# A change to a kernel

A Trainium2 kernel in raw Bass. Each change is traced through the code before it is run; then its result is given, and at the end why.

## The inputs

From the reference program:

~~~python
D_MODEL = 1024
BATCH = 1
SEQ = 1024
DEPTH = 1
DEC_BATCH = 8
DEC_SEQ = 4
PAST_LEN = 2048
PAGE_SIZE = 128
D_MIX = D_MODEL
D_A = D_MIX // 2
N_BLK_A = 8
BLK_W_A = D_A // N_BLK_A
CONV_W = 4
RG_C = 8.0
D_B = D_MIX - D_A
HEAD_DIM = 64
N_HEADS_B = D_B // HEAD_DIM
DILATED_CFG = ((128, 1), (512, 4), (2048, 16))
WIN_MAX = max(w for w, _ in DILATED_CFG)
Q_BLK = 128
ROPE_THETA = 10000.0
N_GROUPS = 4
N_EXP_PER_GROUP = 4
N_EXPERTS = N_GROUPS * N_EXP_PER_GROUP
TOP_K_INNER = 2
D_EXPERT = 512
DN_ALPHA = (2.0 * DEPTH) ** 0.25
DN_BETA = (8.0 * DEPTH) ** -0.25
LN_EPS = 1e-5
NEG_INF = -1e30
kernel_name = "hymba_rglru_dilated_hmoe_step"
F32 = jnp.float32
~~~

The reference program's inputs, by name, type and shape:

~~~text
x_prompt: float32 [1, 1024, 1024]
x_sample: float32 [8, 4, 1024]
state_conv: float32 [8, 3, 512]
state_rglru: float32 [8, 512]
cache_win_k: float32 [8, 2048, 8, 64]
cache_win_v: float32 [8, 2048, 8, 64]
c_prompt: float32 [1, 1024]
c_sample: float32 [8, 1024]
w_ada: float32 [1024, 6144]
b_ada: float32 [6144]
w_in: float32 [1024, 2560]
conv_w: float32 [4, 512]
conv_b: float32 [512]
w_rg_a: float32 [8, 64, 64]
b_rg_a: float32 [8, 64]
w_rg_x: float32 [8, 64, 64]
b_rg_x: float32 [8, 64]
rg_lambda: float32 [512]
g_norm_a: float32 [512]
g_norm_b: float32 [512]
w_out: float32 [1024, 1024]
ln1_g: float32 [1024]
ln1_b: float32 [1024]
w_router_group: float32 [1024, 4]
b_router_group: float32 [4]
w_router_expert: float32 [4, 1024, 4]
b_router_expert: float32 [4, 4]
w_exp_gate: float32 [16, 1024, 512]
w_exp_up: float32 [16, 1024, 512]
w_exp_down: float32 [16, 512, 1024]
ln2_g: float32 [1024]
ln2_b: float32 [1024]
~~~

## The kernel

This version passes the check below. Parts that the changes do not touch are left out, as marked.

~~~python
import math
from contextlib import ExitStack
import numpy as np
import concourse.bass as bass
from concourse import mybir
F32 = mybir.dt.float32
F32R = mybir.dt.float32r
I32 = mybir.dt.int32
ALU = mybir.AluOpType
ACT = mybir.ActivationFunctionType
X = mybir.AxisListType.X
P = 128
D = 1024
KD = D // P
SEQ = 1024
NT = SEQ // P
B = 8
TS = 4
NS = B * TS
TOK = SEQ + NS
DA = 512
CT = DA // P
DB = 512
H = 8
HD = 64
PAIRS = H // 2
PAST = 2048
# ... lines 28 to 32 left out
NE = 16
NG = 4
# ... lines 35 to 41 left out
NEAR = 512
FARM = (PAST - NEAR) // 16
SKEYS = NEAR + TS * FARM + NS
# ... lines 45 to 48 left out
class Sem:
    def __init__(self, sem, unit=1, credit=0):
        self.sem, self.unit, self.credit = sem, unit, credit
    def at(self, events):
        value = (events + self.credit) * self.unit
        assert not isinstance(value, int) or value > 0, "no wait is needed here"
        return value
# ... lines 56 to 74 left out
def block_semaphores(nc, ctx):
    taken = []
    def new(name):
        taken.append(nc.alloc_semaphore(name))
# ... lines 79 to 84 left out
def program(nc, a, out, dram):
    ctx = ExitStack()
    with ctx:
        def alloc(c):
            return lambda name, shape, dt=F32: c.enter_context(nc.sbuf_tensor(name, shape, dt))
        sb = alloc(ctx)
        ident = sb("ident", [P, P])
        cols = sb("cols", [P, 40])
# ... lines 93 to 98 stand in the diff
            at_a = aligned(nc.sbuf_base)
            gelu_in = sbl("gelu_in", [P, CT, TOK])
            ssq = sbl("ssq", [P, NT + 1, CT])
            logits = sbl("logits", [P, NT + 1, NG + NE])
            with ExitStack() as c2:
# ... lines 104 to 107 left out
                at_v = aligned(nc.sbuf_base)
                v = sb2("v", [P, NT + 1, DB])
                front(nc, a, out, dram, ident, cols, silu, gelu_in, ssq, qT, kT, v, at_q, at_v, s_cache)
                at_b = aligned(nc.sbuf_base)
                ybT = sb2("ybT", [P, PAIRS, TOK])
                at_r = aligned(nc.sbuf_base)
                ring0 = {"at": at_r, "slots": sb2("ring0", [P, 4, 4, DB]),
                         "wo": nc.alloc_sbuf_tensor_at("wo_early", [P, 4, D], F32, offset=at_r + 2 * 16 * DB)}
                attention(nc, a, out, dram, ident, silu, qT, kT, v, ybT, ring0, s_ring0)
# ... lines 117 to 123 stand in the diff
                    "w": sb4("w12", [P, 2, NT + 1]),
                    "slot": sb4("slot_i", [P, 2, NT + 1], I32),
                    "expert": sb4("expert_i", [1, SLOT_TILES], I32),
# ... lines 127 to 130 left out
                with ExitStack() as c5:
                    sb5 = alloc(c5)
                    new_sem = block_semaphores(nc, c5)
                    ew = {
# ... lines 135 to 137 left out
                        "s_gate": Sem(new_sem("e_wgate"), 16),
                        "s_up": Sem(new_sem("e_wup"), 16),
# ... lines 140 to 146 stand in the diff
    CH = TOK // 3
    RING, RAW = 6, 2
    PIECE = 4 * P * KD
# ... lines 150 to 152 left out
    NTT = NT + 1
# ... lines 154 to 163 left out
    with ExitStack() as ctx:
# ... lines 165 to 168 left out
        S = lambda n, unit=1: Sem(new_sem(n), unit)
# ... lines 170 to 173 left out
        wh = sb("n_wh", [P, RING, 1024], F32R)
        at_wl = aligned(nc.sbuf_base)
        wl = sb("n_wl", [P, RING, 1024], F32R)
# ... lines 177 to 193 left out
        xt = [place(f"n_xt{i}", [P, D], at_v + i * 4 * D) for i in range(4)]
# ... lines 195 to 199 left out
        rows = place("rows", [40, P], at_wl + 5 * PIECE + 3072)
        mod = place("mod", [P, 2, HALF], at_wl + 3 * PIECE)
        slot = lambda i: at_q + 4 * TOK * i
# ... lines 203 to 214 left out
        s_rows = S("n_rows", 16)
# ... lines 216 to 271 left out
        rows_of = lambda t: P if t < NT else NS
# ... lines 273 to 278 left out
        def _(sp):
# ... lines 280 to 305 left out
            def copy_cache(n):
                b, (src, dst) = n % B, ((kc, ko), (vc, vo))[n // B]
                sp.dma_start(dst[b:b + 1, 0:PAST - TS, :], src[b:b + 1, TS:PAST, :]).then_inc(s_cache.sem, s_cache.unit)
            sp.dma_start(crow[0:1, :], a["c_prompt"]).then_inc(s_c.sem, s_c.unit)
            sp.dma_start(crow[1:NSEQ, :], a["c_sample"]).then_inc(s_c.sem, s_c.unit)
            sp.dma_start(ident[:, :], a["k_ident"]).then_inc(s_c.sem, s_c.unit)
# ... lines 312 to 332 left out
            for z in (a["conv_w"].rearrange("j (c p) -> (j c) p", p=P), a["conv_b"].rearrange("(c p) -> c p", p=P),
# ... lines 334 to 336 left out
                sp.dma_start(rows[r:r + z.shape[0], :], z).then_inc(s_rows.sem, s_rows.unit)
# ... lines 338 to 374 left out
        def _(pe):
# ... lines 376 to 399 left out
            def constants_rows():
                pe.wait_ge(s_ms.sem, s_ms.at(2))
                pe.wait_ge(s_rows.sem, s_rows.at(7))
# ... lines 403 to 535 left out
        def _(act):
            kp, vp = (out[n].rearrange("o s h d -> (o s) (h d)") for n in ("k_p", "v_p"))
            def upper(n):
                act.wait_ge(s_wr[n % RAW].sem, s_wr[n % RAW].at(n // RAW + 1))
                if n >= RING:
                    s, value = piece_done(n - RING)
                    act.wait_ge(s.sem, s.at(value))
                nc.scalar.copy(wh[:, n % RING, :], wr[:, n % RAW, :]).then_inc(s_wh.sem, s_wh.unit)
# ... lines 544 to 605 left out
            def evict_v(t):
# ... lines 607 to 616 left out
                act.dma_start(vp[t * P:(t + 1) * P, :] if t < NT else dram["v_new"], v_all[0:n, t, :]).then_inc(s_vo.sem, s_vo.unit)
            def turned_qk(m):
# ... lines 619 to 625 left out
                if m < NTT:
                    act.dma_start(kp[t * P:(t + 1) * P, :] if t < NT else dram["k_new"], rot[0:n, m % ROT, :]).then_inc(s_ko[m % ROT].sem, s_ko[m % ROT].unit)
# ... lines 628 to 644 left out
            nc.scalar.activation(sm[:, 0, :], cols[:, LM:LM + CT], ACT.Abs).then_inc(s_sm.sem, s_sm.unit)
# ... lines 646 to 703 left out
        def _(v):
            st = Steps(v, s_ch)
            def lower(n):
                v.wait_ge(s_wh.sem, s_wh.at(n + 1))
                nc.vector.tensor_tensor(wl[:, n % RING, :], wr[:, n % RAW, :], wh[:, n % RING, :], ALU.subtract).then_inc(s_wl.sem, s_wl.unit)
# ... lines 709 to 715 left out
            def constant_columns():
                v.wait_ge(s_pr.sem, s_pr.at(1))
                nc.vector.tensor_copy(cols[:, :], psX[:, 0:40]).then_inc(s_co.sem, s_co.unit)
# ... lines 719 to 876 left out
def attention(nc, a, out, dram, ident, silu, qT, kT, v_all, ybT, ring0, s_ring0):
    FIRST = 2 * D // MW
    GROUPS = (NMOD * D // MW - FIRST) // QUAD
    RING = 4
    STEPS = PAIRS * NT
    PIECES = GROUPS * KD
    assert STEPS == 2 * PIECES
    HALF = 4
    with ExitStack() as ctx:
# ... lines 886 to 888 left out
        S = lambda n, unit=1: Sem(new_sem(n), unit)
# ... lines 890 to 927 left out
        rows = [divmod(s, NT) for s in range(STEPS)]
# ... lines 929 to 937 left out
        def _(sp):
# ... lines 939 to 942 left out
            for n in range(PIECES):
                g, k = divmod(n, KD)
                if n >= RING:
                    sp.wait_ge(s_mm.sem, s_mm.at(n - RING + 1))
                at = (FIRST + QUAD * g) * MW
                sp.dma_start(wring[:, n % RING, :], w_ada[:, k, at:at + QUAD * MW]).then_inc(s_mw[n % RING].sem, s_mw[n % RING].unit)
# ... lines 949 to 952 left out
                if n % 4 == 3:
                    b = CT + n // 4
                    sp.dma_start(ov[b:b + 1, 0:PAST - TS, :], cv[b:b + 1, TS:PAST, :]).then_inc(s_cp.sem, s_cp.unit)
            for c in range(4):
                rows = a["cache_win_k"][c].rearrange("s h d -> s (h d)")[PAST - NEAR:PAST, :]
                sp.dma_start(ring0["slots"][:, c, :, :], rows.rearrange("(p i) n -> p i n", i=4)).then_inc(s_ring0[c].sem, s_ring0[c].unit)
            for dst, new in ((ok, "k_new"), (ov, "v_new")):
                sp.dma_start(dst[:, PAST - TS:PAST, :], dram[new].rearrange("(b t) n -> b t n", t=TS)).then_inc(s_cp.sem, s_cp.unit)
# ... lines 961 to 968 left out
        def _(pe):
# ... lines 970 to 992 left out
            def turn_divisor(s):
                pe.wait_ge(s_rb.sem, s_rb.at(s + 1))
                nc.tensor.transpose(psY[:, 1, :], rB[:, s % 2, :, :].rearrange("p h d -> p (h d)"), ident[:, :]).then_inc(s_rt.sem, s_rt.unit)
# ... lines 996 to 1006 left out
            def modulate(n):
                g, k = divmod(n, KD)
                pe.wait_ge(s_mw[n % RING].sem, s_mw[n % RING].at(n // RING + 1))
# ... lines 1010 to 1032 left out
        def _(v):
# ... lines 1034 to 1066 left out
            def write(s):
# ... lines 1068 to 1070 left out
                nc.vector.tensor_tensor(ybT[:, p, t * P:(t + 1) * P], psY[:, 0, :], rD[:, s % 2, :], ALU.mult).then_inc(s_y.sem, s_y.unit)
# ... lines 1072 to 1093 left out
        def _(act):
# ... lines 1095 to 1130 left out
            for g in range(GROUPS):
                act.wait_ge(s_me.sem, s_me.at(g + 1))
                for j in range(QUAD):
                    at = (FIRST + QUAD * g + j) * MW
                    act.dma_start(dram["mod"][:, at:at + MW], mod[QROWS * j:QROWS * j + NSEQ, g, :]).then_inc(s_mo.sem, s_mo.unit)
            act.wait_ge(s_mo.sem, s_mo.at(GROUPS * QUAD))
def sampling(nc, a, ident, qT, kT, v_all, ya, ybT, ssq, at_v, split, ring0, s_ring0, s_wo):
    G = B // 4
    KT_ = 8
    RING = 10
    PIECES = 8 * 2 * G
    NPC = 4 * 2 * G
    NW = 4
    with ExitStack() as ctx:
# ... lines 1145 to 1148 left out
        S = lambda n, unit=1: Sem(new_sem(n), unit)
        ring1 = sb("s_ring", [P, RING - 4, 4, DB])
# ... lines 1151 to 1175 left out
        s_ring = [*s_ring0, *(S(f"s_r{j}", 16) for j in range(4, RING))]
# ... lines 1177 to 1208 left out
        near = [P] * 4 + [FARM] * 4
        at = [0, P, 2 * P, 3 * P] + [NEAR + FARM * i for i in range(4)]
# ... lines 1211 to 1213 left out
        slot = lambda n: ring0["slots"][:, n % RING, :, :] if n % RING < 4 else ring1[:, n % RING - 4, :, :]
        k_piece = lambda g, h, c: 8 * g + 4 * h + c
        v_piece = lambda g, h, c: NPC + 8 * g + 4 * h + c
        def consumed(n):
            kind, rest = divmod(n, NPC)
            g, h, c = rest // 8, rest // 4 % 2, rest % 4
            if kind == 0:
                return s_tp, 2 * (8 * g + 4 * h + 3) + c // 2 + 1
            return s_pv, 2 * g + h + 1
        def rows_of(n):
            kind, rest = divmod(n, NPC)
            return a[("cache_win_k", "cache_win_v")[kind]][4 * (rest // 8) + rest % 4].rearrange("s h d -> s (h d)")
# ... lines 1226 to 1244 stand in the diff
            for i in range(NW):
                sp.dma_start(wo[:, i, :], w[:, CT + i, :]).then_inc(s_wo[i].sem, s_wo[i].unit)
# ... lines 1247 to 1256 left out
        def _(pe):
            def turn(u, h):
                g, i = divmod(u, KT_)
# ... lines 1260 to 1263 left out
                for cc in range(2):
                    piece = k_piece(g, i // 4, 2 * h + cc)
                    if i % 4 == 0:
                        pe.wait_ge(s_ring[piece % RING].sem, s_ring[piece % RING].at(piece // RING + 1))
                    for p in range(PAIRS):
                        last = nc.tensor.transpose(psK[:, 2 * h + cc, p, 0:n], slot(piece)[0:n, i % 4, p * P:(p + 1) * P], ident[0:n, 0:n])
                last.then_inc(s_tp.sem, s_tp.unit)
            def scores(u):
                g, i = divmod(u, KT_)
# ... lines 1273 to 1292 left out
            def turn_weights(g, r):
# ... lines 1294 to 1300 left out
                else:
                    pe.wait_ge(s_ka.sem, s_ka.at(KT_ * G))
                    pe.wait_ge(s_kd.sem, s_kd.at(KT_ * G))
# ... lines 1304 to 1306 left out
            def values(g, part):
# ... lines 1308 to 1311 left out
                for i in range(4) if part == 0 else range(4, KT_ + 1):
                    for c in range(4):
                        if i < KT_:
                            piece = v_piece(g, i // 4, c)
                            if i % 4 == 0:
                                pe.wait_ge(s_ring[piece % RING].sem, s_ring[piece % RING].at(piece // RING + 1))
# ... lines 1318 to 1335 left out
            def broadcast(x, dst):
                pe.wait_ge(s_dg.sem, s_dg.at(x + 1))
                pe.wait_ge(s_z.sem, s_z.at(3))
                if x == 1:
                    pe.wait_ge(s_ka.sem, s_ka.at(KT_ * G))
                    pe.wait_ge(s_kd.sem, s_kd.at(KT_ * G))
# ... lines 1342 to 1351 left out
            for u in range(KT_ * G):
# ... lines 1353 to 1356 left out
                if 4 <= u < KT_:
                    squares(2 * (u - 4))
                if u == KT_:
# ... lines 1360 to 1362 left out
                if KT_ + 2 <= u <= KT_ + 4:
                    turn_weights(0, u - KT_ - 2)
            scores(KT_ * G - 1)
# ... lines 1366 to 1376 left out
        def _(act):
            def evict(u):
                n = near[u % KT_]
# ... lines 1380 to 1383 left out
            def upper(x, c):
                act.wait_ge(s_ma.sem, s_ma.at(2 * CT * x + 2 * c + 2))
                if x == 0 and c == 0:
                    act.wait_ge(s_q.sem, s_q.at(1))
# ... lines 1388 to 1406 stand in the diff
                    upper(0, u - 7)
                if u == KT_ + 1:
                    act.wait_ge(s_lg.sem, s_lg.at(1))
                    nc.scalar.activation(lg[:, :], lg[:, :], ACT.Exp, scale=-1.0, bias=mn[:, 0:1], accum_out=den[:, 0:1]).then_inc(s_pr.sem, s_pr.unit)
# ... lines 1411 to 1428 stand in the diff
            def evict(u):
                n = near[u % KT_]
# ... lines 1431 to 1448 left out
            def row_sums(x):
                if x == 0:
                    st.link(nc.vector.tensor_reduce(rab[:, 0, :], ssq[:, 0:NT, :], X, ALU.add))
# ... lines 1452 to 1456 left out
            def diagonal(x):
# ... lines 1458 to 1460 left out
                nc.vector.tensor_tensor(dg[:, :, :], ident[:, :].unsqueeze(1).to_broadcast([P, NT, P]),
                                        rab[:, x, :].unsqueeze(2).to_broadcast([P, NT, P]), ALU.mult).then_inc(s_dg.sem, s_dg.unit)
            def scale(x, c, parts):
# ... lines 1464 to 1466 left out
                y = (ya, ybT)[x]
                for j, p in enumerate(parts):
                    nc.vector.tensor_tensor(y[:, c, 512 * j:512 * (j + 1)], y[:, c, 512 * j:512 * (j + 1)], p, ALU.mult).then_inc(s_ma.sem, s_ma.unit)
            def lower(x, c):
                v.wait_ge(s_hi.sem, s_hi.at(CT * x + c + 1))
                src, hi, dst = ((ya, yah, yal), (ybT, ybh, ybl))[x]
# ... lines 1473 to 1482 left out
            def add(g):
                v.wait_ge(s_y.sem, s_y.at(g + 1))
                src = psS[:, 0, 0:PAIRS * NS].rearrange("p (c n) -> p c n", c=PAIRS)
                if g == 0:
                    nc.vector.tensor_copy(ybT[:, :, SEQ:TOK], src).then_inc(s_yy.sem, s_yy.unit)
                else:
                    v.wait_ge(s_yy.sem, s_yy.at(g))
                    nc.vector.tensor_tensor(ybT[:, :, SEQ:TOK], ybT[:, :, SEQ:TOK], src, ALU.add).then_inc(s_yy.sem, s_yy.unit)
# ... lines 1491 to 1500 left out
            for u in range(KT_ * G):
# ... lines 1502 to 1506 left out
                if u == KT_:
                    row_sums(1)
                    mask(0)
                if KT_ + 1 <= u < KT_ + 1 + CT:
                    lower(0, u - KT_ - 1)
                if u == KT_ + 2:
                    turned(0, 0)
                if u == KT_ + 4:
                    turned(0, 2)
                if u == KT_ + 5:
# ... lines 1517 to 1525 left out
            add(0)
            for c in range(2, CT):
# ... lines 1528 to 1534 stand in the diff
    with ExitStack() as ctx:
        new_sem = block_semaphores(nc, ctx)
# ... lines 1537 to 1539 left out
        S = lambda n, unit=1: Sem(new_sem(n), unit)
        at_w = ring0["at"] + 2 * 16 * DB
        xt = place("x_xt", [P, 2, D], ring0["at"])
        z = place("x_z", [P, 2, D], ring0["at"] + 8 * D)
        assert aligned(nc.sbuf_base) == at_w + 4 * 4 * D
        rest = sb("x_wo_rest", [P, KD // 2, D])
        wo = lambda i: ring0["wo"][:, i, :] if i < KD // 2 else rest[:, i - KD // 2, :]
        wol = place("x_wol", [P, KD, D], at_w, F32R)
        yah, ybh, yal, ybl = (split[n] for n in ("yah", "ybh", "yal", "ybl"))
        woh = sb("x_woh", [P, KD, D], F32R)
        u2 = place("x_u2", [P, 2, D], at_v)
        u2T = place("x_u2T", [P, KD, P], at_v + 8 * D)
        zz = place("x_zz", [P, D], at_v + 12 * D)
        lt = place("x_lt", [P, P], at_v + 16 * D)
# ... lines 1554 to 1556 left out
        lng = sb("x_lng", [P, D])
        lnb = sb("x_lnb", [P, D])
# ... lines 1559 to 1562 left out
        x1 = sb("x_x1", [P, 2, D])
        ones = place("x_ones", [NS, P], at_v + 16 * D + 512)
        sqs = place("x_sqs", [P, CT, NS], at_v + 16 * D + 1024)
        rq = sb("x_rq", [NS, 2])
        dq = place("x_dq", [NS, 2, NS], at_v + 16 * D + 1536)
# ... lines 1568 to 1574 left out
        s_w = [*s_wo, *(S(f"x_w{i}", 16) for i in range(CT, KD))]
# ... lines 1576 to 1600 left out
        s_sd = S("x_sd")
        s_rs = S("x_rs")
        s_nb = S("x_nb")
# ... lines 1604 to 1609 stand in the diff
        s_l = S("x_l")
# ... lines 1611 to 1618 stand in the diff
        FEATURES = list(range(CT, KD)) + list(range(CT))
        rows_of = lambda t: P if t < NT else NS
        cols_of = lambda t: slice(t * P, t * P + rows_of(t))
# ... lines 1622 to 1625 left out
        def _(sp):
# ... lines 1627 to 1629 left out
            def load(t):
                if t >= 2:
                    sp.wait_ge(s_z.sem, s_z.at(t - 1))
# ... lines 1633 to 1639 stand in the diff
            for i in range(CT, KD):
                sp.dma_start(wo(i), w[:, FEATURES[i], :]).then_inc(s_w[i].sem, s_w[i].unit)
            prompt_mod = lambda k: modrow[0:1, names[k] * D:(names[k] + 1) * D].to_broadcast([P, D])
            sp.dma_start(mods["sc2"][:, :], prompt_mod("sc2")).then_inc(s_g[0].sem, s_g[0].unit)
            sp.dma_start(lnb[:, :], a["ln1_b"].rearrange("(o n) -> o n", o=1).to_broadcast([P, D])).then_inc(s_g[1].sem, s_g[1].unit)
            sp.dma_start(mods["sh2"][:, :], prompt_mod("sh2")).then_inc(s_g[2].sem, s_g[2].unit)
            sp.dma_start(lng[:, :], a["ln1_g"].rearrange("(o n) -> o n", o=1).to_broadcast([P, D])).then_inc(s_g[3].sem, s_g[3].unit)
            sp.dma_start(mods["gt1"][:, :], prompt_mod("gt1")).then_inc(s_gt.sem, s_gt.unit)
            load(0)
            load(1)
# ... lines 1650 to 1656 left out
                for b in range(B):
                    sp.dma_start(modq[k][TS * b:TS * (b + 1), :], modrow[1 + b:2 + b, j * D:(j + 1) * D].to_broadcast([TS, D])).then_inc(s_cq.sem, s_cq.unit)
            for t in range(NTT):
# ... lines 1660 to 1668 stand in the diff
            nc.gpsimd.memset(logits[:, NT, :], 0.0).then_inc(s_z0.sem, s_z0.unit)
            nc.gpsimd.memset(one[:, :], 1.0).then_inc(s_z0.sem, s_z0.unit)
            nc.gpsimd.memset(wr[:, :, :], 0.0).then_inc(s_z0.sem, s_z0.unit)
            nc.gpsimd.memset(ones[:, :], 1.0).then_inc(s_z0.sem, s_z0.unit)
            pool.wait_ge(s_ss.sem, s_ss.at(1))
            pool.wait_ge(s_z0.sem, s_z0.at(5))
# ... lines 1675 to 1682 stand in the diff
                nc.gpsimd.tensor_tensor(x1[0:n, par, :], z[0:n, par, :], lng[0:n, :], ALU.mult).then_inc(s_gain.sem, s_gain.unit)
                pool.wait_ge(s_gain.sem, s_gain.at(t + 1))
                nc.gpsimd.tensor_tensor(x1[0:n, par, :], x1[0:n, par, :], lnb[0:n, :], ALU.add).then_inc(s_x1.sem, s_x1.unit)
        @block.vector
        def _(v):
            st = Steps(v, s_ch)
            def lower_w(i):
                k = FEATURES[i]
                v.wait_ge(s_wh.sem, s_wh.at(i + 1))
                nc.vector.scalar_tensor_tensor(out=wol[:, i, :], in0=wo(i), scalar=cols[:, GA + k:GA + k + 1], in1=woh[:, i, :],
                                               op0=ALU.mult, op1=ALU.subtract).then_inc(s_wl.sem, s_wl.unit)
            def sample_sums():
                st.after(nc.vector.tensor_reduce(rq[:, 0:1], ssq[0:NS, NT, :], X, ALU.add))
# ... lines 1696 to 1698 left out
            def sample_diagonal():
                v.wait_ge(s_rab.sem, s_rab.at(1))
                nc.vector.tensor_tensor(dq[:, :, :], ident[0:NS, 0:NS].unsqueeze(1).to_broadcast([NS, 2, NS]),
                                        rq[:, :].unsqueeze(2).to_broadcast([NS, 2, NS]), ALU.mult).then_inc(s_dq.sem, s_dq.unit)
            def sample_rows():
                v.wait_ge(s_bq.sem, s_bq.at(1))
                v.wait_ge(s_sq.sem, s_sq.at(1))
                for x, y in enumerate((ya, ybT)):
                    r = psR[:, 64 + x * NS:64 + (x + 1) * NS].unsqueeze(1).to_broadcast([P, CT, NS])
                    nc.vector.tensor_tensor(y[:, :, sample], y[:, :, sample], r, ALU.mult).then_inc(s_mq.sem, s_mq.unit)
            def sample_lower():
                for x, (src, hi, dst) in enumerate(((ya, yah, yal), (ybT, ybh, ybl))):
                    v.wait_ge(s_yh.sem, s_yh.at(x + 1))
                    nc.vector.tensor_tensor(dst[:, :, sample], src[:, :, sample], hi[:, :, sample], ALU.subtract).then_inc(s_yl.sem, s_yl.unit)
            def selector():
                st.link(nc.vector.tensor_tensor(sel[:, :], ident[:, 0:NL], ident[:, 32:32 + NL], ALU.add))
                st.link(nc.vector.tensor_tensor(sel[:, :], sel[:, :], ident[:, 64:64 + NL], ALU.add))
                nc.vector.tensor_tensor(sel[:, :], sel[:, :], ident[:, 96:96 + NL], ALU.add).then_inc(s_sel.sem, s_sel.unit)
            def gains(m, rows, tmp):
# ... lines 1718 to 1723 left out
                st.link(nc.vector.scalar_tensor_tensor(out=tmp, in0=sc, scalar=1.0, in1=lnb[0:rows, :], op0=ALU.add, op1=ALU.mult))
# ... lines 1725 to 1728 left out
                st.link(nc.vector.scalar_tensor_tensor(out=sc, in0=sc, scalar=1.0, in1=lng[0:rows, :], op0=ALU.add, op1=ALU.mult))
            def residual(t):
# ... lines 1731 to 1736 left out
                if t >= 2:
                    v.wait_ge(s_gain.sem, s_gain.at(t - 1))
# ... lines 1739 to 1752 left out
            def modulate(t):
# ... lines 1754 to 1756 left out
                if t >= 2:
                    v.wait_ge(s_o2[par].sem, s_o2[par].at(t // 2))
                    v.wait_ge(s_ut.sem, s_ut.at(t - 1))
                st.link(nc.vector.tensor_tensor(u2[0:n, par, :], z[0:n, par, :], m["sc2"][0:n, :], ALU.mult))
                nc.vector.tensor_tensor(u2[0:n, par, :], u2[0:n, par, :], m["sh2"][0:n, :], ALU.add).then_inc(s_u2.sem, s_u2.unit)
            def route(t):
                n = rows_of(t)
                if t == 0:
                    v.wait_ge(s_c.sem, s_c.at(NC))
                v.wait_ge(s_r.sem, s_r.at(t + 1))
                nc.vector.tensor_tensor(logits[0:n, t, :], psR[0:n, 32:32 + NL], br[0:n, :], ALU.add).then_inc(s_lo.sem, s_lo.unit)
# ... lines 1768 to 1776 left out
            gains(mods, P, u2[0:P, 1, :])
            for t in range(NTT):
# ... lines 1779 to 1781 left out
                if t == 2:
                    sample_lower()
# ... lines 1784 to 1795 stand in the diff
        def _(act):
            def upper_w(i):
                k = FEATURES[i]
                act.wait_ge(s_w[i].sem, s_w[i].at(1))
                nc.scalar.activation(woh[:, i, :], wo(i), ACT.Copy, scale=cols[:, GA + k:GA + k + 1]).then_inc(s_wh.sem, s_wh.unit)
# ... lines 1801 to 1816 left out
            def partial(t):
                n = rows_of(t)
                act.wait_ge(s_l.sem, s_l.at(t + 1))
                if t >= 1:
                    act.wait_ge(s_r.sem, s_r.at(t))
                nc.scalar.copy(lt[:, 0:n], psL[:, 0:n]).then_inc(s_lt.sem, s_lt.unit)
            act.wait_ge(s_e.sem, s_e.at(1))
            nc.scalar.activation(sqs[:, :, :], ybT[:, :, sample], ACT.Square).then_inc(s_sq.sem, s_sq.unit)
            for i in range(KD):
# ... lines 1826 to 1833 stand in the diff
                        act.wait_ge(s_mq.sem, s_mq.at(x + 1))
# ... lines 1835 to 1841 stand in the diff
        @block.tensor
        def _(pe):
# ... lines 1844 to 1869 left out
            def turn_u(t):
                n = rows_of(t)
                pe.wait_ge(s_u2.sem, s_u2.at(t + 1))
                if t >= 1:
                    pe.wait_ge(s_ue.sem, s_ue.at(t))
                for k in range(KD):
                    last = nc.tensor.transpose(psU[:, k, 0:n], u2[0:n, t % 2, k * P:(k + 1) * P], ident[0:n, 0:n])
                last.then_inc(s_ut.sem, s_ut.unit)
# ... lines 1878 to 1897 left out
            for t in range(NTT):
# ... lines 1899 to 1903 left out
                if t >= 2:
                    turn_u(t - 2)
# ... lines 1906 to 1913 stand in the diff
            router(NT)
            gather(NT)
def routing(nc, a, out, dram, ident, logits, route, ew):
    NTT = NT + 1
    with ExitStack() as ctx:
# ... lines 1919 to 1921 left out
        S = lambda n, unit=1, credit=0: Sem(new_sem(n), unit, credit)
        ranks = sb("ranks", [P, 4])
        valid = sb("valid", [P, NTT])
        before = sb("before", [P, P])
# ... lines 1926 to 1954 left out
        slot = sb("slot_f", [P, 2, NTT])
# ... lines 1956 to 1977 left out
        def _(sp):
# ... lines 1979 to 1982 left out
            sp.dma_start(dram["tok"].rearrange("(k p) o -> k (p o)", p=P), zero[:, :]).then_inc(s_z.sem, s_z.unit)
            for name in ("gate", "up"):
                sp.dma_start(ew[name][:, :, :], a[f"w_exp_{name}"][0, :, :].rearrange("(k p) f -> p k f", p=P)).then_inc(ew[f"s_{name}"].sem, 16)
            sp.wait_ge(s_sc.sem, s_sc.at(2 * NTT))
            sp.dma_start(idrow[:, :], dram["tok"].rearrange("(k p) o -> k (p o)", p=P)).then_inc(s_id.sem, s_id.unit)
        @block.gpsimd
        def _(pool):
# ... lines 1990 to 1993 left out
            for t in range(NTT):
                rows = P if t < NT else NS
                for k in range(2):
                    nc.gpsimd.indirect_dma_start(
                        out=dram["tok"], out_offset=bass.IndirectOffsetOnAxis(ap=route["slot"][0:rows, k, t:t + 1], axis=0),
                        in_=tokid[0:rows, t:t + 1], in_offset=None).then_inc(s_sc.sem, s_sc.unit)
# ... lines 2000 to 2006 left out
        def _(pe):
# ... lines 2008 to 2012 left out
            nc.tensor.transpose(psI[:, :], idrow[:, :], ident[0:SLOT_TILES, 0:SLOT_TILES]).then_inc(s_it.sem, s_it.unit)
        @block.vector
        def _(v):
# ... lines 2016 to 2046 left out
            st.link(nc.vector.tensor_tensor(route["w"][:, 0, :], r1[:, :], pg[:, :], ALU.mult))
            st.after(nc.vector.tensor_tensor(route["w"][:, 1, :], route["w"][:, 0, :], e1[:, :], ALU.mult))
# ... lines 2049 to 2071 left out
            for k in range(2):
                st.link(nc.vector.tensor_tensor(pick[:, :, :], hot[:, k, :, :], slotE[:, :, :].rearrange("p e t -> p t e"), ALU.mult))
                st.link(nc.vector.tensor_reduce(slot[:, k, :], pick[:, :, :], X, ALU.add))
            nc.vector.tensor_copy(route["slot"][:, :, :], slot[:, :, :]).then_inc(s_slot.sem, s_slot.unit)
# ... lines 2076 to 2079 left out
            st.link(nc.vector.tensor_copy(route["expert"][:, :], ekr[0:1, :]))
            st.link(nc.vector.tensor_copy(route["end"][:, :], end[0:1, :]))
            st.link(nc.vector.tensor_scalar(even[:, :, :], tiles_k[0:1, :].rearrange("p (i j) -> p i j", j=2)[:, 1:, 0:1],
                                            end[0:1, NE - 1:NE], None, ALU.is_lt))
            st.link(nc.vector.tensor_reduce(npair[:, :], even[:, :, 0], X, ALU.add))
# ... lines 2085 to 2091 stand in the diff
        ps = lambda n, s: ctx.enter_context(nc.psum_tensor(n, s, F32))
        S = lambda n, unit=1, credit=0: Sem(new_sem(n), unit, credit)
        s_pass = new_sem("e_pass")
        s_gu_w, s_d_w = {n: ew[f"s_{n}"] for n in ("gate", "up")}, ew["s_d"]
# ... lines 2096 to 2136 left out
        def each_pair(eng, fn, start=0):
            with eng.Fori(start, FULL) as i:
                fn(2 * i)
            n = eng.value_load(route["pairs"][0:1, 0:1], min_val=FULL, max_val=PAIRED)
# ... lines 2141 to 2150 left out
        def _(sp):
            def load_gate_up(e):
                for name, split in (("gate", GUC // 2), ("up", GUC)):
                    sp.wait_ge(s_wl.sem, s_wl.at(GUC * (e - 1) + split))
                    sp.dma_start(ew[name][:, :, :], a[f"w_exp_{name}"][ds(e, 1), :, :].rearrange("o (k p) f -> p (o k) f", p=P)).then_inc(s_gu_w[name].sem, s_gu_w[name].unit)
            def load_down(e):
                if not isinstance(e, int) or e >= 1:
                    sp.wait_ge(s_dl.sem, s_dl.at(KF * e))
                sp.dma_start(ew["down"][:, :, :], a["w_exp_down"][ds(e, 1), :, :].rearrange("o (k p) f -> p (o k) f", p=P)).then_inc(s_d_w.sem, s_d_w.unit)
# ... lines 2160 to 2168 left out
            with sp.Fori(FULL + 1, PAIRED + 1) as i:
                with sp.If(i > n):
                    for par in range(2):
                        for half in range(2):
                            sp.dma_start(dram["y"][ds((2 * i + par) * P, P), half * 512:(half + 1) * 512], zero[:, :]).then_inc(s_un.sem, s_un.unit)
# ... lines 2174 to 2177 left out
        def _(act):
            def split(e, t, name):
# ... lines 2180 to 2183 left out
                for k in range(0, KD, 2):
                    nc.scalar.copy(w[name][H_][:, k:k + 2, :], ew[name][:, k:k + 2, :]).then_inc(s_wh.sem, s_wh.unit)
            def split_down(e, t):
# ... lines 2187 to 2189 left out
                for k in range(KF):
                    nc.scalar.copy(w["down"][H_][:, k, :], ew["down"][:, k, :]).then_inc(s_dh.sem, s_dh.unit)
# ... lines 2192 to 2203 left out
            def y_half(t, half):
# ... lines 2205 to 2208 left out
                act.dma_start(dram["y"][ds(t * P, P), half * 512:(half + 1) * 512], y[:, half, :]).then_inc(s_o[half].sem, s_o[half].unit)
            def pair(t0):
                for par in range(2):
# ... lines 2212 to 2215 left out
                    when_new(act, t + 2, split, "gate")
                    x_half(t + 2, par, 1)
                    when_new(act, t + 2, split, "up")
# ... lines 2219 to 2221 left out
            split(0, 0, "gate")
            x_half(0, 0, 0)
            x_half(0, 0, 1)
            split(0, 0, "up")
            split_down(0, 0)
            gate_tanh(0, 0)
            when_new(act, 1, split, "gate")
            x_half(1, 1, 0)
            x_half(1, 1, 1)
            when_new(act, 1, split, "up")
# ... lines 2232 to 2244 left out
        def _(pool):
# ... lines 2246 to 2250 left out
            def fetch(t, par):
                pool.wait_ge(s_t.sem, s_t.at(2 * (t - 1)))
                nc.gpsimd.tensor_copy(ids[:, par:par + 1], route["ids"][:, ds(t, 1)]).then_inc(s_id.sem, s_id.unit)
                pool.wait_ge(s_id.sem, s_id.at(t + 1))
                pool.sem_inc(s_pass, 1)
                nc.gpsimd.indirect_dma_start(
                    out=xg[:, par, :], out_offset=None, in_=dram["u2"],
                    in_offset=bass.IndirectOffsetOnAxis(ap=ids[:, par:par + 1], axis=0)).then_inc(s_x[par].sem, s_x[par].unit)
# ... lines 2259 to 2264 stand in the diff
            fetch(3, 1)
            t = each_pair(pool, pair, 2)
            pair(t)
        @block.vector
        def _(v):
            def rest(e, t, name):
                first = GUC // 2 if name == "up" else 0
                for i in range(GUC // 2):
                    v.wait_ge(s_wh.sem, s_wh.at(GUC * e + first + i + 1))
                    nc.vector.tensor_tensor(w[name][L_][:, 2 * i:2 * i + 2, :], ew[name][:, 2 * i:2 * i + 2, :], w[name][H_][:, 2 * i:2 * i + 2, :],
                                            ALU.subtract).then_inc(s_wl.sem, s_wl.unit)
            def rest_down(e, t):
                for k in range(KF):
                    v.wait_ge(s_dh.sem, s_dh.at(KF * e + k + 1))
                    nc.vector.tensor_tensor(w["down"][L_][:, k, :], ew["down"][:, k, :], w["down"][H_][:, k, :], ALU.subtract).then_inc(s_dl.sem, s_dl.unit)
# ... lines 2280 to 2395 left out
def finish(nc, a, out, dram, ident, route, s_cache=None, cached=0):
    NTT = NT + 1
    J = 5
    LAG = 3
    with ExitStack() as ctx:
# ... lines 2401 to 2403 left out
        S = lambda n, unit=1: Sem(new_sem(n), unit)
        gt = sb("f_gt", [P, D])
        gq = sb("f_gq", [NS, D])
        lng = sb("f_lng", [P, D])
        lnb = sb("f_lnb", [P, D])
        y = sb("f_y", [P, 2, NTT, D])
        x1 = sb("f_x1", [P, NTT, D])
# ... lines 2411 to 2417 left out
        s_gq = S("f_gq", 16)
# ... lines 2419 to 2439 left out
        rows_of = lambda t: P if t < NT else NS
# ... lines 2441 to 2443 left out
        def _(sp):
# ... lines 2445 to 2447 left out
            for t in range(NTT):
# ... lines 2449 to 2451 left out
                sp.dma_start(x1[0:n, t, :], dram["x1"][t * P:t * P + n, :]).then_inc(s_x[t].sem, s_x[t].unit)
                if t == 0:
                    sp.dma_start(lng[:, :], a["ln2_g"].rearrange("(o n) -> o n", o=1).to_broadcast([P, D])).then_inc(s_lg.sem, s_lg.unit)
                    sp.dma_start(lnb[:, :], a["ln2_b"].rearrange("(o n) -> o n", o=1).to_broadcast([P, D])).then_inc(s_lb.sem, s_lb.unit)
            for t in range(NTT):
                sp.wait_ge(s_o.sem, s_o.at(t + 1))
                sp.dma_start(yp[t * P:(t + 1) * P, :] if t < NT else ys, x1[0:rows_of(t), t, :]).then_inc(s_out.sem, s_out.unit)
# ... lines 2459 to 2462 left out
        def _(pool):
            for t in range(NTT):
                n = rows_of(t)
                for k in range(2):
                    nc.gpsimd.indirect_dma_start(
                        out=y[0:n, k, t, :], out_offset=None, in_=dram["y"],
                        in_offset=bass.IndirectOffsetOnAxis(ap=route["slot"][0:n, k, t:t + 1], axis=0)).then_inc(s_y[t].sem, s_y[t].unit)
            pool.wait_ge(s_lb.sem, s_lb.at(1))
            for t in range(NTT):
                n = rows_of(t)
                pool.wait_ge(s_g.sem, s_g.at(t + 1))
                nc.gpsimd.tensor_tensor(x1[0:n, t, :], x1[0:n, t, :], lnb[0:n, :], ALU.add).then_inc(s_o.sem, s_o.unit)
# ... lines 2475 to 2487 left out
        def _(v):
# ... lines 2489 to 2491 left out
            for k in range(2):
                nc.vector.tensor_tensor(dg[:, k, :, :], ident[:, :].unsqueeze(1).to_broadcast([P, NTT, P]),
                                        route["w"][:, k, :].unsqueeze(2).to_broadcast([P, NTT, P]), ALU.mult).then_inc(s_dg.sem, s_dg.unit)
            v.wait_ge(s_gt.sem, s_gt.at(1))
            def combine(t):
# ... lines 2497 to 2499 left out
                if t == NT:
                    v.wait_ge(s_gq.sem, s_gq.at(B))
# ... lines 2502 to 2516 left out
            def gain(t):
# ... lines 2518 to 2520 left out
                nc.vector.tensor_tensor(x1[0:n, t, :], z[0:n, t % LAG, :], lng[0:n, :], ALU.mult).then_inc(s_g.sem, s_g.unit)
# ... lines 2522 to 2531 left out
        def _(act):
            for b in range(B):
                act.dma_start(gq[TS * b:TS * (b + 1), :], modrow[1 + b:2 + b, J * D:(J + 1) * D].to_broadcast([TS, D])).then_inc(s_gq.sem, s_gq.unit)
# ... lines 2535 to 2605 left out
_SCRATCH = [("mod", (1 + B, NMOD * D)), ("x1", (TOK, D)), ("u2", (TOK, D)), ("tok", (SLOT_TILES * P, 1)),
            ("y", (SLOT_TILES * P, D)), ("k_new", (NS, DB)), ("v_new", (NS, DB))]
def kernel(**inputs):
# ... lines 2609 to 2615 left out
    dram = {n: nc.dram_tensor(f"scratch_{n}", s, F32, kind="Internal").ap() for n, s in _SCRATCH}
# ... lines 2617 to 2619 left out
~~~

## The check

Each version is built for the chip and then run in the instruction-level simulator with its race detector on. The run must end, and the outputs must be finite and agree with the reference within bounds. A version can fail by a data race, a semaphore race, a deadlock, NaN or inf, wrong values, a read of memory that it has not written, or a refusal by the build. The simulator fills memory that was never written with NaN and refuses most reads of bytes that still belong to an earlier tile.

## Change 1, to the kernel above

~~~diff
--- before.py
+++ after.py
@@ -93,6 +93,7 @@
         silu = sb("silu", [P, KD, NSEQ])
         s_ring0 = [Sem(nc.alloc_semaphore(f"ring{j}"), 16) for j in range(4)]
         s_wo = [Sem(nc.alloc_semaphore(f"wo{j}"), 16) for j in range(4)]
+        s_rows = {n: [Sem(nc.alloc_semaphore(f"{n}_rows{p}"), 16) for p in range(2)] for n in ("x1", "u2")}
         s_cache = Sem(nc.alloc_semaphore("cache"), 16)
         with ExitStack() as late:
             sbl = alloc(late)
@@ -117,7 +118,7 @@
                 split = {n: nc.alloc_sbuf_tensor_at(n, [P, CT, TOK], F32R, offset=at)
                          for n, at in (("yah", at_q), ("ybh", at_q + 4 * CT * TOK), ("yal", at_a), ("ybl", at_b))}
                 sampling(nc, a, ident, qT, kT, v, gelu_in, ybT, ssq, at_v, split, ring0, s_ring0, s_wo)
-                mixing(nc, a, out, dram, ident, cols, gelu_in, ybT, ssq, logits, at_v, split, ring0, s_wo)
+                mixing(nc, a, out, dram, ident, cols, gelu_in, ybT, ssq, logits, at_v, split, ring0, s_wo, s_rows)
             with ExitStack() as c4:
                 sb4 = alloc(c4)
                 route = {
@@ -140,7 +141,7 @@
                         "s_d": Sem(new_sem("e_wdn"), 16),
                     }
                     routing(nc, a, out, dram, ident, logits, route, ew)
-                    experts(nc, a, out, dram, ident, route, ew)
+                    experts(nc, a, out, dram, ident, route, ew, s_rows)
                 finish(nc, a, out, dram, ident, route, s_cache, 12)
 def front(nc, a, out, dram, ident, cols, silu, ga, ssq, qT, kT, v_all, at_q, at_v, s_cache):
     CV, CB, BA, BX, LM = 0, 16, 20, 24, 28
@@ -1226,19 +1227,22 @@
         @block.sync
         def _(sp):
             sp.dma_start(bias[:, :], a["k_sbias"][:, 0, :]).then_inc(s_b.sem, s_b.unit)
-            def near_load(n):
+            def load(n):
                 if n >= RING:
                     s, value = consumed(n - RING)
                     sp.wait_ge(s.sem, s.at(value))
-                sp.dma_start(slot(n), rows_of(n)[PAST - NEAR:PAST, :].rearrange("(p i) n -> p i n", i=4)).then_inc(s_ring[n % RING].sem, s_ring[n % RING].unit)
-            for n in (*range(8, 12), *range(16, 20), *range(24, 28)):
-                if n == 10:
+                if n // 4 % 2 == 0:
+                    sp.dma_start(slot(n), rows_of(n)[PAST - NEAR:PAST, :].rearrange("(p i) n -> p i n", i=4)).then_inc(s_ring[n % RING].sem, s_ring[n % RING].unit)
+                else:
+                    sp.dma_start(slot(n)[0:FARM], rows_of(n)[0:PAST - NEAR, :].rearrange("(m i) n -> m i n", i=16)[:, 0:4, :]).then_inc(s_ring[n % RING].sem, s_ring[n % RING].unit)
+            for n in range(4, PIECES):
+                if n == 8:
                     sp.dma_start(own[:, :], a["k_own"]).then_inc(s_in.sem, s_in.unit)
                     sp.dma_start(sel[:, :, :], a["k_sel"]).then_inc(s_in.sem, s_in.unit)
                 if n == 18:
                     sp.wait_ge(s_lg.sem, s_lg.at(1))
                     sp.dma_start(bias[:, :], a["k_sbias"][:, 1, :]).then_inc(s_b.sem, s_b.unit)
-                near_load(n)
+                load(n)
             s, value = consumed(v_piece(0, 1, 3))
             sp.wait_ge(s.sem, s.at(value))
             w = a["w_out"].rearrange("(k p) n -> p k n", p=P)
@@ -1388,19 +1392,9 @@
                     act.wait_ge(s_own.sem, s_own.at(1))
                 src, dst = ((ya, yah), (ybT, ybh))[x]
                 nc.scalar.copy(dst[:, c, 0:SEQ], src[:, c, 0:SEQ]).then_inc(s_hi.sem, s_hi.unit)
-            def far_load(n):
-                if n >= RING:
-                    s, value = consumed(n - RING)
-                    act.wait_ge(s.sem, s.at(value))
-                nc.scalar.dma_start(slot(n)[0:FARM], rows_of(n)[0:PAST - NEAR, :].rearrange("(m i) n -> m i n", i=16)[:, 0:4, :]).then_inc(s_ring[n % RING].sem, s_ring[n % RING].unit)
-            for n in range(4, 8):
-                far_load(n)
             nc.scalar.copy(kown[:, :, :], kT[:, :, SEQ:TOK]).then_inc(s_own.sem, s_own.unit)
             for u in range(KT_ * G):
                 evict(u)
-                if u == KT_:
-                    for n in range(12, 16):
-                        far_load(n)
                 if u < CT:
                     nc.scalar.activation(sq[:, u, :], ybT[:, u, 0:SEQ], ACT.Square).then_inc(s_sq.sem, s_sq.unit)
                 if 7 <= u < 7 + CT:
@@ -1411,18 +1405,12 @@
                 if u == KT_ + 3:
                     act.wait_ge(s_pt.sem, s_pt.at(2))
                     nc.scalar.copy(pT[0:FARM, 4:8, :], psP[0:FARM, :, :]).then_inc(s_pc.sem, s_pc.unit)
-            for n in range(20, 24):
-                far_load(n)
             act.wait_ge(s_lg.sem, s_lg.at(2))
             nc.scalar.activation(lg[:, :], lg[:, :], ACT.Exp, scale=-1.0, bias=mn[:, 1:2], accum_out=den[:, 1:2]).then_inc(s_pr.sem, s_pr.unit)
             act.wait_ge(s_pt.sem, s_pt.at(5))
             nc.scalar.copy(weights[1][0:FARM, 4:8, :], turn_to[1][1][0:FARM, :, :]).then_inc(s_pc.sem, s_pc.unit)
-            for n in range(28, 30):
-                far_load(n)
             for c in range(CT):
                 upper(1, c)
-            for n in range(30, 32):
-                far_load(n)
         @block.vector
         def _(v):
             st = Steps(v, s_ch)
@@ -1528,7 +1516,7 @@
                 lower(1, c)
             weigh(1)
             add(1)
-def mixing(nc, a, out, dram, ident, cols, ya, ybT, ssq, logits, at_v, split, ring0, s_wo):
+def mixing(nc, a, out, dram, ident, cols, ya, ybT, ssq, logits, at_v, split, ring0, s_wo, s_rows):
     GA = 32
     NTT = NT + 1
     NL = NG + NE
@@ -1604,6 +1592,8 @@
         s_n = S("x_n")
         s_gain = S("x_gain")
         s_x1 = S("x_x1")
+        s_gq = S("x_gq")
+        s_x1q = S("x_x1q")
         s_u2 = S("x_u2")
         s_ut = S("x_ut")
         s_ue = S("x_ue")
@@ -1611,8 +1601,7 @@
         s_lt = S("x_lt")
         s_r = S("x_r")
         s_lo = S("x_lo")
-        s_o1 = [S(f"x_o1{p}", 16) for p in range(2)]
-        s_o2 = [S(f"x_o2{p}", 16) for p in range(2)]
+        s_o1, s_o2 = s_rows["x1"], s_rows["u2"]
         block = ctx.enter_context(nc.Block())
         modrow = dram["mod"]
         NC = 4 + NG - 1
@@ -1633,7 +1622,10 @@
                 sp.dma_start(xt[0:rows_of(t), t % 2, :], xp[t * P:(t + 1) * P, :] if t < NT else xsm).then_inc(s_x[t % 2].sem, s_x[t % 2].unit)
             def store(t):
                 n = rows_of(t)
-                sp.wait_ge(s_x1.sem, s_x1.at(t + 1))
+                if t < NT:
+                    sp.wait_ge(s_x1.sem, s_x1.at(t + 1))
+                else:
+                    sp.wait_ge(s_x1q.sem, s_x1q.at(1))
                 sp.dma_start(dram["x1"][t * P:t * P + n, :], x1[0:n, t % 2, :]).then_inc(s_o1[t % 2].sem, s_o1[t % 2].unit)
                 sp.wait_ge(s_u2.sem, s_u2.at(t + 1))
                 sp.dma_start(dram["u2"][t * P:t * P + n, :], u2[0:n, t % 2, :]).then_inc(s_o2[t % 2].sem, s_o2[t % 2].unit)
@@ -1660,9 +1652,6 @@
                 if t + 2 < NTT:
                     load(t + 2)
                 store(t)
-            for s in (s_o1, s_o2):
-                sp.wait_ge(s[0].sem, s[0].at(NT // 2 + 1))
-                sp.wait_ge(s[1].sem, s[1].at(NT // 2))
         @block.gpsimd
         def _(pool):
             nc.gpsimd.memset(half[:, :], -0.5).then_inc(s_z0.sem, s_z0.unit)
@@ -1675,8 +1664,8 @@
             nc.gpsimd.tensor_tensor(rq[:, :], rq[:, :], half[:, :], ALU.pow).then_inc(s_rab.sem, s_rab.unit)
             for i in (1, 3):
                 pool.wait_ge(s_g[i].sem, s_g[i].at(1))
-            for t in range(NTT):
-                n, par = rows_of(t), t % 2
+            for t in range(NT):
+                n, par = P, t % 2
                 pool.wait_ge(s_u2.sem, s_u2.at(t + 1))
                 if t >= 2:
                     pool.wait_ge(s_o1[par].sem, s_o1[par].at(t // 2))
@@ -1784,12 +1773,17 @@
                 if t >= 3:
                     route(t - 3)
                 offset(t)
+                if t == NT:
+                    route(t - 2)
                 if t == 3:
                     v.wait_ge(s_o2[1].sem, s_o2[1].at(1))
                     v.wait_ge(s_ut.sem, s_ut.at(2))
                     gains(modq, NS, u2[0:NS, 1, :])
                 modulate(t)
-            route(NT - 2)
+            v.wait_ge(s_o1[0].sem, s_o1[0].at(NT // 2))
+            nc.vector.tensor_tensor(x1[0:NS, 0, :], z[0:NS, 0, :], lng[0:NS, :], ALU.mult).then_inc(s_gq.sem, s_gq.unit)
+            v.wait_ge(s_gq.sem, s_gq.at(1))
+            nc.vector.tensor_tensor(x1[0:NS, 0, :], x1[0:NS, 0, :], lnb[0:NS, :], ALU.add).then_inc(s_x1q.sem, s_x1q.unit)
             route(NT - 1)
             route(NT)
         @block.scalar
@@ -1826,8 +1820,11 @@
                 upper_w(i)
             for t in range(NTT):
                 if t == NT:
+                    partial(t - 2)
                     turned_u(t - 1)
                 deviation(t)
+                if t == NT:
+                    partial(t - 1)
                 normalize(t)
                 if t == 1:
                     for x, (src, dst) in enumerate(((ya, yah), (ybT, ybh))):
@@ -1835,7 +1832,7 @@
                         nc.scalar.copy(dst[:, :, sample], src[:, :, sample]).then_inc(s_yh.sem, s_yh.unit)
                 if 1 <= t < NT:
                     turned_u(t - 1)
-                if t >= 1:
+                if 1 <= t < NT - 1:
                     partial(t - 1)
             turned_u(NT)
             partial(NT)
@@ -1906,8 +1903,8 @@
                 product(t, 1)
                 if t >= 2:
                     router(t - 2)
+            turn_u(NT - 1)
             gather(NT - 2)
-            turn_u(NT - 1)
             router(NT - 1)
             gather(NT - 1)
             turn_u(NT)
@@ -2085,7 +2082,7 @@
             st.link(nc.vector.tensor_copy(route["pairs"][:, :], npair[:, :]))
             v.wait_ge(s_it.sem, s_it.at(1))
             st.link(nc.vector.tensor_copy(route["ids"][:, :], psI[:, :]))
-def experts(nc, a, out, dram, ident, route, ew):
+def experts(nc, a, out, dram, ident, route, ew, s_rows):
     with ExitStack() as ctx:
         new_sem = block_semaphores(nc, ctx)
         sb = lambda n, s, dt=F32: ctx.enter_context(nc.sbuf_tensor(n, s, dt))
@@ -2259,6 +2256,9 @@
             def pair(t0):
                 for par in range(2):
                     fetch(t0 + par, par)
+            for rows in s_rows["x1"], s_rows["u2"]:
+                pool.wait_ge(rows[0].sem, rows[0].at(NT // 2 + 1))
+                pool.wait_ge(rows[1].sem, rows[1].at(NT // 2))
             fetch(0, 0)
             fetch(1, 1)
             fetch(2, 0)
~~~

### Trace

1. Hunks in order.
- `program` allocates `s_rows`, four semaphores outside every block, and passes it to `mixing` and `experts`.
- In `sampling`, the sync queue takes all ring loads 4..31 (`s_ring`, `slot(n)`), and the ACT far loads with their waits go.
- In `mixing`, `s_o1, s_o2` become `s_rows`, `s_gq` and `s_x1q` are new, and the end waits on the stores go.
- Pool's gain loop stops at t = 7, and DVE does tile 8 (`x1[0:NS, 0]`).
- `route(6)`, `partial(6)`, `partial(7)` and `turn_u(7)` change place.
- In `experts`, Pool waits for all stores before `fetch(0, 0)`.

2. Can the single load queue stall? `NPC` = 16, `PIECES` = 32, `RING` = 10. Loads 4..9 need no wait. n = 10 waits for `consumed(0)`: `s_tp` at 2*3+0+1 = 7. n = 17 waits for `consumed(7)`: 2*7+1+1 = 16, the end of group 0's turns, which use pieces 0..7. At n = 18 the queue waits for `s_lg` 1, which needs group 0's scores. Turns 8..15 need pieces 8..15, issued before n = 18. n = 26 waits for `s_pv` 1, which needs pieces 16..19. n = 30 waits for `s_pv` 2, which needs pieces up to 23. Every wait points at earlier loads, so there is no cycle here.

3. Are the slots and counts unchanged? Near loads fill 128 partitions. Far loads fill `[0:FARM]` = 96, and the turn reads `slot(piece)[0:n]` with n from `near`. PE waits `s_ring[piece % RING].at(piece // RING + 1)`, with one load per slot per round. `wo` overlays slots 2 and 3, whose last pieces 22 and 23 are covered by `consumed(v_piece(0, 1, 3))`, `s_pv` 2.

4. Did an ACT access lean on the removed waits? The waits reached `s_tp` 31 and `s_pv` 2. `upper(1, c)` writes `ybh` over prompt columns of `kT`. Its data wait `s_ma` at 2*CT+2c+2 remains, and the sample columns were copied to `kown` by ACT and lie outside `0:SEQ`. The bias reload keeps its `s_lg` wait. No lost order shows in the printed lines.

5. Tile 8 on DVE. Writes: `x1[0:NS, 0, :]`, after `s_o1[0].at(NT // 2)` = 4 events, the stores of t = 0, 2, 4, 6. Store 6 itself waited for Pool's `s_x1` 7, so Pool's older write is ordered too. The input `z[0:NS, 0, :]` was just read by `modulate(8)`. The in-place add waits for `s_gq` 1, needed because the Trainium skill's VectorE page says DRAIN does not make a read-after-write safe. Store 8 waits for `s_x1q` 1. The operands are SBUF tiles starting at partition 0, so the two-input quadrant rule is met. `residual(8)` wants `s_gain` 7 of the 8 remaining events.

6. Does the new order at t = 8 deadlock? ACT `partial(6)` needs `s_l` 7 from PE's `router(6)`, which comes in PE's loop trip 8, and `s_r` 6. PE's `turn_u(7)` needs `s_u2` 8 (DVE trip 7) and `s_ue` 7 (ACT trip 7). ACT's `turned_u(7)` follows it. `gather(6)` has `partial(6)` behind it, so DVE's `route(6)` with `s_r` 7 is met. `router(7)` follows `turned_u(7)`, and ACT's `partial(7)` gets `s_l` 8 and `s_r` 7 without needing tile 8's normalization. `normalize(8)` needs DVE's `offset(8)`, issued before `route(6)`. Then `modulate(8)`, `turn_u(8)` and the tail run. Partials come as 0..5 in trips 1..6, then 6, 7, 8: each once. No cycle appears.

7. Counts in `experts`: parity 0 stores t = 0, 2, 4, 6, 8, five events = `NT // 2 + 1`; parity 1 gives four. Pool's gather from `dram["u2"]` is therefore ordered after the stores.

8. What else did the removed waits cover? The stores read SBUF: `x1[0:n, t % 2, :]` and `u2[0:n, t % 2, :]`. At the end of `mixing`, `u2` store 6 is covered by `modulate(8)` with `s_o2[0].at(4)`, but nothing in `mixing` waits for `u2` stores 7 and 8. Are their bytes reused before Pool's wait?

9. Addresses. `u2` is placed at `at_v`, two halves of 4096 bytes. `yah` at `at_q` and `ybh` at `at_q + 4 * CT * TOK` are 16,896 bytes each; if `qT` and `kT` fill exactly these, `at_v` is 33,792 past `at_q`. The store bytes are then 33,792..41,984 past `at_q`. The `c2` stack closes after `mixing`, and `c4` allocates from the same base: a small `route`, then `ew`. Each expert matrix of `ew` is 1024*512 floats over 128 partitions, 16,384 bytes, three making 49,152. From `at_q` plus the small `route` tiles they span beyond 41,984. So an expert weight tile lies over `u2`. Lines 135–137 are left out; in the order gate, up, down it is `down`.

10. Is the first write to that tile ordered after the stores? `routing` loads gate and up with no wait on `s_rows`. In `experts`, `load_down(0)` has no wait in its body, since `if not isinstance(e, int) or e >= 1` skips it. Only Pool waits on `s_rows`, inside the `experts` block. Both the stores and the weight loads are issued by sync. Does the shared queue order them? The DMA page of the Trainium skill says descriptors on one engine start in order, nothing orders DMAs across the 16 engines, and the completion semaphore is the order an author has. The 32-row store and the 128-row load need not put the same partitions on the same engines. A block end orders instructions; no printed line makes it wait for DMA completion. This is a write over bytes an unfinished store may still be reading.

11. `x1` lies past `woh`, beyond 151,040 from `at_q`; it probably meets only late expert tiles. Store 7 of `x1` is likewise unwaited, but the printed lines do not place an early write there.

12. Weighing: the ring loads, tile 8 and the reordering close. The open place is the `u2` store reads against the weight load into the same bytes, with the only completion wait sitting on another engine. Long routing work would hide it in time. The forecast is a data race, with a pass possible if the detector treats sync DMAs as ordered or the unseen load sits behind Pool.

Verdict before the run: it fails with a data race (chance of passing: 42 in 100).

### Result

The version passed the check.

## Why change 1 passed

A near version failed with a semaphore race:

~~~text
SemaphoreRace: DVE (I-6688) increments semaphore 150:x_gain from 8 to 9 and is not ordered after Pool (I-6440)'s wait for it >= 8, which can be met by Pool (I-6438) (incremented it to 8) and also by this update: on hardware the wait may pass after either.
~~~

From that version to this one:

~~~diff
--- before.py
+++ after.py
@@ -1593,4 +1593,6 @@
         s_gain = S("x_gain")
         s_x1 = S("x_x1")
+        s_gq = S("x_gq")
+        s_x1q = S("x_x1q")
         s_u2 = S("x_u2")
         s_ut = S("x_ut")
@@ -1621,5 +1623,8 @@
             def store(t):
                 n = rows_of(t)
-                sp.wait_ge(s_x1.sem, s_x1.at(t + 1))
+                if t < NT:
+                    sp.wait_ge(s_x1.sem, s_x1.at(t + 1))
+                else:
+                    sp.wait_ge(s_x1q.sem, s_x1q.at(1))
                 sp.dma_start(dram["x1"][t * P:t * P + n, :], x1[0:n, t % 2, :]).then_inc(s_o1[t % 2].sem, s_o1[t % 2].unit)
                 sp.wait_ge(s_u2.sem, s_u2.at(t + 1))
@@ -1777,7 +1782,7 @@
                 modulate(t)
             v.wait_ge(s_o1[0].sem, s_o1[0].at(NT // 2))
-            nc.vector.tensor_tensor(x1[0:NS, 0, :], z[0:NS, 0, :], lng[0:NS, :], ALU.mult).then_inc(s_gain.sem, s_gain.unit)
-            v.wait_ge(s_gain.sem, s_gain.at(NTT))
-            nc.vector.tensor_tensor(x1[0:NS, 0, :], x1[0:NS, 0, :], lnb[0:NS, :], ALU.add).then_inc(s_x1.sem, s_x1.unit)
+            nc.vector.tensor_tensor(x1[0:NS, 0, :], z[0:NS, 0, :], lng[0:NS, :], ALU.mult).then_inc(s_gq.sem, s_gq.unit)
+            v.wait_ge(s_gq.sem, s_gq.at(1))
+            nc.vector.tensor_tensor(x1[0:NS, 0, :], x1[0:NS, 0, :], lnb[0:NS, :], ALU.add).then_inc(s_x1q.sem, s_x1q.unit)
             route(NT - 1)
             route(NT)
~~~

The near version broke at the handover of tile 8 from Pool to DVE. Pool's last trip, t = 7, raises `s_gain` to 8 and waits `s_gain.at(t + 1)`, which is 8. DVE's tile-8 multiply waits for `s_o1[0]` at `NT // 2` = 4. That covers the even stores up to t = 6 and says nothing about Pool's trip 7.

In the near version that multiply also incremented `s_gain`. The message names the pair: DVE I-6688's update and Pool I-6440's wait for 8, properly met by Pool I-6438. With `x_gain` at 7, DVE's increment could itself make 8, so Pool's in-place add could start on an unfinished product.

Here the multiply increments `s_gq` and the add `s_x1q`. Each has one increment, and DVE and `store(8)` wait for 1. Only Pool now raises `s_gain` and `s_x1`. Sharing `s_x1` would likely have exposed store 7's wait for 8 the same way, though the message does not name it. The rule is that an increment that another engine's wait does not count, but that is able to meet it, must be ordered after that wait, or after the increments that the wait counted.

The relocated store waits find their counts because `s_rows` is allocated in `program`, outside the block semaphores.

The trace in hindsight. Step 10 went wrong. From "no printed line makes it wait for DMA completion" it moved to a race between the `u2` stores and `load_down(0)`. The overlap rested on step 9's assumed tile order and sizes.

It also left out half of the cited rule. On one queue of one engine, the DMA page says, a later descriptor's completion guarantees that an earlier one has finished reading, though not writing. The suspected pair is an earlier store reading SBUF and a later load writing it, both issued by `sp`, so the stale-read hazard did not transfer directly. Across engines nothing is ordered, so this rule alone does not settle the 32-row store. The run reported no race there. Whether the bytes overlap is not established.

Step 5 closed too early. It counted the `s_gain` events but never asked why `s_gq` and `s_x1q` are separate. The printed `s_o1[0]` wait does not order DVE behind Pool's trip 7, and the message confirms that nothing else orders DVE's update after Pool's wait for 8. The counts in steps 2, 6 and 7 hold.

To carry over. When one tile of a loop moves to another engine, check whether its increments can meet the old engine's last wait on a shared semaphore. When judging DMA reuse of SBUF, separate write-after-read from read-after-write before applying the queue rule.
